# A change to a kernel

A Trainium2 kernel in Tile. Each change is traced through the code before it is run; then its result is given, and at the end why.

## The inputs

From the reference program:

~~~python
D_MODEL = 1024
BATCH = 1
SEQ = 512
DEPTH = 1
N_HEADS = 16
N_KV_HEADS = 2
GROUP = N_HEADS // N_KV_HEADS
HEAD_DIM = 64
WINDOW = 128
BLOCK = 128
ATTN_SCALE = 1.0 / math.sqrt(HEAD_DIM)
NEG_INF = -1e30
POOL_WINDOWS = (2, 4, 8, 16)
N_POOL_GROUPS = len(POOL_WINDOWS)
POOL_GROUP = 128
POOL_W = N_POOL_GROUPS * POOL_GROUP
Q_W = N_HEADS * HEAD_DIM
KV_W = N_KV_HEADS * HEAD_DIM
IN_W = Q_W + 2 * KV_W + POOL_W + 2 * D_MODEL
SPLITS = (Q_W, Q_W + KV_W, Q_W + 2 * KV_W, Q_W + 2 * KV_W + POOL_W, Q_W + 2 * KV_W + POOL_W + D_MODEL)
PEER_HEADS = 8
N_KEYS = 128
N_EXPERTS = N_KEYS * N_KEYS
D_KEY = 256
D_HALF = D_KEY // 2
PEER_TOPK = 16
PEER_CHUNK = 128
EPS = 1e-5
MIX_WIDTH = D_MODEL
ATTN_WIDTH = MIX_WIDTH // 2
ATTN_HEADS = ATTN_WIDTH // HEAD_DIM
SGU_WIDTH = MIX_WIDTH - ATTN_WIDTH
SGU_GROUP_DIM = 64
SGU_GROUPS = SGU_WIDTH // SGU_GROUP_DIM
SGU_CHUNK = 128
DILATED_PATTERNS = ((128, 1), (512, 4), (2048, 16))
BLOCK_Q = 128
ROPE_THETA = 500000.0
def setup_inputs(seed=0):
    out = dict(first_inputs(seed))
    for name, value in second_inputs(seed + 1).items():
        if name != "x":
            out[name + "_2"] = value
    return out
def setup_inputs(seed=0):
    import zlib
    import numpy as np
    out = dict(_drawn_inputs(seed))
    spreads = {}
    factors = {'attn_sinks': 5.386, 'sgu_ln_gain_2': 6.123, 'sgu_ln_bias_2': 33.727}
    for name, (base, spread) in spreads.items():
        noise = np.random.default_rng([zlib.crc32(name.encode()), seed]).standard_normal(out[name].shape)
        drawn = base * np.exp(spread * noise) if base else spread * noise
        out[name] = __import__('jax').numpy.asarray(drawn.astype(out[name].dtype))
    for name, factor in factors.items():
        out[name] = (out[name] * factor).astype(out[name].dtype)
    return out
~~~

## The kernel

This version passes the check below. Parts that the changes do not touch are left out, as marked.

~~~python
from contextlib import ExitStack
import numpy as np
import concourse.bass as bass
import concourse.tile as tile
from concourse import mybir
from concourse._compat import with_exitstack
F32 = mybir.dt.float32
F32R = mybir.dt.float32r
BF16 = mybir.dt.bfloat16
I32 = mybir.dt.int32
U32 = mybir.dt.uint32
AF = mybir.ActivationFunctionType
OP = mybir.AluOpType
AX = mybir.AxisListType
PSUM = bass.MemoryType.PSUM
S = 512
D = 1024
NT = S // 128
ND = D // 128
NEG = -1e30
NPARK = 68
NLEAD = 3
GATH = (0, 1, 2, 2)
PARKS = ((), (2, 2), (2, 2), (2, 2))
OGV = ((), (0, 2), (0, 2), (0, 2))
INV_FREQ = [1.0, 0.1939227432012558, 0.03760603070259094, 0.007292664609849453,
            0.0014142135623842478, 0.00027424818836152554, 5.3182957344688475e-05, 1.0313385246263351e-05]
TWO_PI = [6.28125, 0.0019378662109375, -2.562999725341797e-06, 3.968374517882012e-09]
PI_LO = 3.1415925
def row_bcast(ap, n):
    return bass.AP(tensor=ap.tensor, offset=ap.offset, ap=[[0, 128], [1, n]])
@with_exitstack
def body(ctx: ExitStack, tc: tile.TileContext, A: dict, out: bass.AP):
    nc = tc.nc
    V, SC, PE, GP, SY = nc.vector, nc.scalar, nc.tensor, nc.gpsimd, nc.sync
    const = ctx.enter_context(tc.tile_pool(name="const", bufs=1, reuse_waits="tile"))
    sm = ctx.enter_context(tc.tile_pool(name="sm", bufs=8, reuse_waits="tile"))
    ident = const.tile([128, 128], F32, name="ident")
    b_in = const.tile([128, 30], F32, name="b_in")
    pool_scale = const.tile([128, 4], F32, name="pool_scale")
    eps = const.tile([128, 2], F32, name="eps")
    V.memset(eps[:, 0:1], 1e-5)
    V.memset(eps[:, 1:2], 1e-6)
    def sqrt_ahead(after):
        w = sm.tile([128, 1], F32, name="warm", bufs=1)
        SC.activation(w, after, AF.Square)
        SC.activation(w, w, AF.Sqrt)
    sqrt_ahead(eps[:, 0:1])
    gn = ctx.enter_context(tc.tile_pool(name="gn", bufs=2, reuse_waits="tile"))
    def gain(name):
        g = gn.tile([128, D], F32, name="gain", tag="gain")
        SY.dma_start(g, row_bcast(A[name], D))
        return g
    def f(ap):
        return ap.bitcast(F32)
    def rstd_newton(var, which):
        w = sm.tile([128, 4], F32, name="nw")
        x, y, a, r = [w[:, k:k + 1] for k in range(4)]
        V.tensor_scalar(x, var, (1e-5, 1e-6)[which], None, op0=OP.add)
        V.tensor_scalar(a.bitcast(U32), x.bitcast(U32), 1, None, op0=OP.logical_shift_right)
        V.tensor_scalar(y.bitcast(U32), a.bitcast(U32), -1.0, 1597463007.0, op0=OP.mult, op1=OP.add)
        for c in (-3.0, -12.0, -768.0):
            V.scalar_tensor_tensor(a, x, y, y, op0=OP.mult, op1=OP.mult)
            V.scalar_tensor_tensor(y, a, c, y, op0=OP.add, op1=OP.mult)
        V.tensor_scalar(r, y, -1.0 / 8192.0, None, op0=OP.mult)
        return r
    def rstd_of(ss, n, which):
        sd = sm.tile([128, 1], F32, name="sd")
        SC.activation(sd, ss, AF.Sqrt, bias=eps[:, which:which + 1], scale=1.0 / n)
        r = sm.tile([128, 1], F32, name="rs")
        V.reciprocal(r, sd)
        return r
    def sumsq(junk_pool, x, n, scale=1.0):
        junk = junk_pool.tile([128, n], BF16, name="junk", tag="junk", bufs=1)
        ss = sm.tile([128, 1], F32, name="ss")
        SC.activation(junk, x, AF.Square, scale=scale, accum_out=ss)
        return ss
    def split_psum(ps, hi, lo, scale=None):
        if scale is None:
            SC.activation(hi, ps, AF.Copy)
            V.tensor_tensor(lo, ps, f(hi), op=OP.subtract)
        else:
            SC.activation(hi, ps, AF.Copy, scale=scale)
            V.scalar_tensor_tensor(lo, ps, scale, f(hi), op0=OP.mult, op1=OP.subtract)
    wps = []
    def wload(src, shape):
        pool = wps[-1]
        raw = pool.tile(shape, F32, name="wraw", tag="wraw", bufs=3)
        SY.dma_start(raw, src)
        hi = pool.tile(shape, F32R, name="whi", tag="whi")
        SC.activation(hi, raw, AF.Copy)
        lo = pool.tile(shape, F32R, name="wlo", tag="wlo")
        V.tensor_tensor(lo, raw, f(hi), op=OP.subtract)
        return hi, lo
    def mm3(ps, ah, al, bh, bl, start, stop):
        PE.matmul(ps, lhsT=ah, rhs=bh, start=start, stop=False)
        PE.matmul(ps, lhsT=ah, rhs=bl, start=False, stop=False)
        PE.matmul(ps, lhsT=al, rhs=bh, start=False, stop=stop)
    def to_feature(pst, xs_of, hi, lo, tiles=range(NT), nd=ND):
        for t in tiles:
            xs = xs_of(t)
            sl = slice(t * 128, (t + 1) * 128)
            for c in range(nd // 4):
                ps = pst.tile([128, 4, 128], F32, name="tr", tag="tr")
                for k in range(4):
                    d = 4 * c + k
                    PE.transpose(ps[:, k, :], xs[:, d * 128:(d + 1) * 128], ident)
                split_psum(ps, hi[:, 4 * c:4 * c + 4, sl], lo[:, 4 * c:4 * c + 4, sl])
    def fm_block(ps, wh, wl, xh, xl, nk):
        for k in range(nk):
            mm3(ps, wh[:, k, :], wl[:, k, :], xh[:, k, :], xl[:, k, :], k == 0, k == nk - 1)
    def halves(mm_pool, srcs, xh, xl, fill, parts=(0, 1)):
        ws = [wload(src, [128, ND, 128]) for src in srcs]
        pss = [mm_pool.tile([128, S], F32, name="mm", tag="mm") for _ in srcs]
        for part in parts:
            sl = slice(part * 256, part * 256 + 256)
            if part == parts[1]:
                fill()
            for (wh, wl), ps in zip(ws, pss):
                fm_block(ps[:, sl], wh, wl, xh[:, :, sl], xl[:, :, sl], ND)
        return pss
    def whole(x):
        return lambda k, sl: x[:, k, sl]
    def token_major(pools, wname, cols, nk, xh, xl, sink, lead=1, group=2, order=range(NT)):
        for n, c in enumerate(cols):
            pss = {t: p.tile([128, 512], F32, name="mm", tag="mm") for t, p in zip(order, pools)}
            kp0 = 0
            while kp0 < nk // 2:
                size = lead if n == 0 and kp0 == 0 else 1
                if kp0 + group >= nk // 2:
                    size = group
                kps = range(kp0, min(kp0 + size, nk // 2))
                ws = {kp: wload(A[wname][c, kp], [128, 2, 512]) for kp in kps}
                for t in order:
                    sl = slice(t * 128, (t + 1) * 128)
                    for kp in kps:
                        wh, wl = ws[kp]
                        for kk in range(2):
                            k = 2 * kp + kk
                            mm3(pss[t], xh(k, sl), xl(k, sl), wh[:, kk, :], wl[:, kk, :],
# ... lines 141 to 144 left out
    with ExitStack() as st:
        wps.append(st.enter_context(tc.tile_pool(name="wpa", bufs=3, reuse_waits="tile")))
        ft = st.enter_context(tc.tile_pool(name="ft", bufs=2, reuse_waits="tile"))
        zq = st.enter_context(tc.tile_pool(name="zq", bufs=1, reuse_waits="tile"))
        sgp = st.enter_context(tc.tile_pool(name="sgp", bufs=1, reuse_waits="tile"))
        pmm = st.enter_context(tc.tile_pool(name="pmm", bufs=3, space=PSUM, reuse_waits="tile"))
        pst = st.enter_context(tc.tile_pool(name="pst", bufs=2, space=PSUM, reuse_waits="tile"))
        xh = ft.tile([128, ND, S], F32R, name="xh", tag="fh")
        xl = ft.tile([128, ND, S], F32R, name="xl", tag="fl")
        poh = zq.tile([128, 4, S], F32R, name="poh")
        pol = zq.tile([128, 4, S], F32R, name="pol")
        first = {}
        with ExitStack() as s1:
            wk = s1.enter_context(tc.tile_pool(name="wkn", bufs=2, reuse_waits="tile"))
            xts = []
            for t in range(NT):
                xt = wk.tile([128, D], F32, name="xt", bufs=4)
# ... lines 162 to 166 left out
            def xs_of(t):
                xt = xts[t]
                r = rstd_of(sumsq(wk, xt, D), D, 0)
                xs = wk.tile([128, D], F32, name="xs")
                V.scalar_tensor_tensor(xs, xt, r, g_mix, op0=OP.mult, op1=OP.mult)
                return xs
# ... lines 173 to 177 left out
        def zblock(blk):
            if blk in first:
                return first.pop(blk)
            wh, wl = wload(A["w_in"][blk], [128, ND, 128])
            ps = pmm.tile([128, S], F32, name="mm", tag="mm")
            fm_block(ps, wh, wl, xh, xl, ND)
            return ps
        with ExitStack() as s1:
            psc = s1.enter_context(tc.tile_pool(name="psc", bufs=1, space=PSUM, reuse_waits="tile"))
            zp = s1.enter_context(tc.tile_pool(name="zp", bufs=1, reuse_waits="tile"))
            mask = zp.tile([128, 256], F32, name="mask")
            SY.dma_start(mask, A["mask_swa"])
            sink = zp.tile([128, 16], F32, name="sink")
            SY.dma_start(sink, row_bcast(A["attn_sinks"], 16))
            recip = zp.tile([128, 4, 16], F32, name="recip")
            SY.dma_start(recip, A["pool_recip"])
            qT = zp.tile([128, 8, S], F32, name="qT")
            kT = zp.tile([128, S], F32, name="kT")
            vT = zp.tile([128, S], F32, name="vT")
            vtok = zp.tile([128, NT, 128], F32, name="vtok")
# ... lines 198 to 204 left out
            tps = pst.tile([128, 4, 128], F32, name="tr", tag="tr")
# ... lines 206 to 208 left out
            with ExitStack() as s2:
                wk = s2.enter_context(tc.tile_pool(name="wkp", bufs=2, reuse_waits="tile"))
                wgr = wk.tile([128, 4, 128], F32, name="wgr", bufs=1)
                SY.dma_start(wgr, A["w_pool_grp"])
                wgh = wk.tile([128, 4, 128], F32R, name="wgh", bufs=1)
                wgl = wk.tile([128, 4, 128], F32R, name="wgl", bufs=1)
                split_psum(wgr, wgh, wgl)
                for j in range(4):
                    ps = zblock(10 + j)
                    p = wk.tile([128, 16 + S], F32, name="pz")
# ... lines 219 to 221 left out
                    for lv in range(j + 1):
                        nx = wk.tile([128, 16 + S], F32, name="pw")
# ... lines 224 to 226 left out
                    ad = wk.tile([128, S], F32, name="pad", bufs=1)
# ... lines 228 to 230 left out
                    ah = wk.tile([128, S], F32R, name="pah", bufs=1)
                    al = wk.tile([128, S], F32R, name="pal", bufs=1)
                    split_psum(ad, ah, al)
                    ps = psc.tile([128, S], F32, name="sc", tag="sc", bufs=2)
                    mm3(ps, wgh[:, j, :], wgl[:, j, :], ah, al, True, True)
                    split_psum(ps, poh[:, j, :], pol[:, j, :], pool_scale[:, j:j + 1])
            att = s1.enter_context(tc.tile_pool(name="att", bufs=2, reuse_waits="tile"))
            oh = ft.tile([128, ND, S], F32R, name="oh", tag="fh")
            ol = ft.tile([128, ND, S], F32R, name="ol", tag="fl")
            for i in range(NT):
                nk = 1 if i == 0 else 2
                k0 = (i + 1 - nk) * 128
                o = att.tile([128, D], F32, name="otok", bufs=1)
                for g in range(2):
                    sl = slice(64 * g, 64 * g + 64)
                    mx = sm.tile([128, 8], F32, name="mx")
                    sb = att.tile([128, 8, 256], F32, name="sb")
                    for h in range(8):
                        if h % 2 == 0:
                            sp2 = psc.tile([128, 2, 256], F32, name="sc", tag="sc", bufs=2)
# ... lines 251 to 257 left out
                    m = sm.tile([128, 8], F32, name="m")
                    V.tensor_tensor(m, mx, sk, op=OP.max)
                    es = sm.tile([128, 8], F32, name="es")
                    V.tensor_tensor(es, sk, m, op=OP.subtract)
                    SC.activation(es, es, AF.Exp)
                    nm = sm.tile([128, 8], F32, name="nm")
                    V.tensor_scalar(nm, m, -1.0, None, op0=OP.mult)
                    sums = sm.tile([128, 8], F32, name="sums")
# ... lines 266 to 270 left out
                    po = psc.tile([128, 8, 64], F32, name="pv", tag="pv")
                    for hp in range(4):
                        tp = pst.tile([128, 4, 128], F32, name="tr", tag="tr")
                        pt = att.tile([128, 4, 128], F32, name="pt")
# ... lines 275 to 291 left out
                for c in range(2):
                    tp = pst.tile([128, 4, 128], F32, name="tr", tag="tr")
# ... lines 294 to 298 left out
            for c in range(8):
                for w in range(2):
                    blk = 14 + 8 * w + c
                    ps = zblock(blk)
                    s_ = sgp.tile([128, S], F32, name=f"sg{w}{c}")
                    SC.activation(s_, ps, AF.Sigmoid, bias=b_in[:, blk:blk + 1])
                    gates.append(s_)
        resid = ctx.enter_context(tc.tile_pool(name="resid", bufs=1, side="right", reuse_waits="tile"))
        hres = resid.tile([128, NT, D], F32, name="hres")
        for t in range(NT):
            SY.dma_start(hres[:, t, :], A["x"][t * 128:(t + 1) * 128, :])
        with ExitStack() as s1:
            pmx = s1.enter_context(tc.tile_pool(name="pmx", bufs=2, space=PSUM, reuse_waits="tile"))
            mh = ft.tile([128, ND, S], F32R, name="mh", tag="fh")
            ml = ft.tile([128, ND, S], F32R, name="ml", tag="fl")
            for c in range(8):
                sg = gates[2 * c:2 * c + 2]
                wh, wl = wload(A["w_attn_up"][c], [128, ND, 128])
                ps = pmm.tile([128, S], F32, name="mm", tag="mm")
                fm_block(ps, wh, wl, oh, ol, ND)
                V.tensor_tensor(sg[0], sg[0], ps, op=OP.mult)
                wh, wl = wload(A["w_pool_up"][c], [128, 4, 128])
                ps = pmm.tile([128, S], F32, name="mm", tag="mm")
                fm_block(ps, wh, wl, poh, pol, 4)
                V.tensor_tensor(sg[1], sg[1], ps, op=OP.mult)
                V.tensor_tensor(sg[0], sg[0], sg[1], op=OP.add)
                split_psum(sg[0], mh[:, c, :], ml[:, c, :])
            def to_h(c, t, ps):
                sl = slice(c * 512, (c + 1) * 512)
                V.tensor_tensor(hres[:, t, sl], hres[:, t, sl], ps, op=OP.add)
            sqrt_ahead(sg[0][:, 0:1])
            token_major([pmm] * 3 + [pmx], "w_o", range(2), ND, whole(mh), whole(ml), to_h)
    with ExitStack() as st:
        wp = st.enter_context(tc.tile_pool(name="wpb", bufs=4, reuse_waits="tile"))
        wps.append(wp)
        keep = st.enter_context(tc.tile_pool(name="keep", bufs=1, reuse_waits="tile"))
        dram = st.enter_context(tc.tile_pool(name="dram", bufs=1, space=bass.MemoryType.DRAM))
        hp = st.enter_context(tc.tile_pool(name="hp", bufs=4, reuse_waits="tile"))
        gt = st.enter_context(tc.tile_pool(name="gt", bufs=4, reuse_waits="tile"))
        psh = st.enter_context(tc.tile_pool(name="psh", bufs=2, space=PSUM, reuse_waits="tile"))
        TD = S - 128
        TG = 16
        NG = TD // TG
        wdr = dram.tile([NG, 128, 128, TG], F32, name="wdr")
        park = dram.tile([max(NPARK, 1), 128, TD], F32, name="park")
        gff = gain("g_ffn")
        io = keep.tile([128, 128], F32, name="io")
        SY.dma_start(io, row_bcast(A["iota"], 128))
        xtok = keep.tile([128, D], F32, name="xtok")
        ix = keep.tile([128, 128], I32, name="ix")
        gw0 = keep.tile([128, 128], F32, name="gw0")
        xh = keep.tile([128, ND, S], F32R, name="x2h")
        xl = keep.tile([128, ND, S], F32R, name="x2l")
        mix = ExitStack()
        pmm = mix.enter_context(tc.tile_pool(name="pmm2", bufs=2, space=PSUM, reuse_waits="tile"))
        with ExitStack() as s1:
            wk = s1.enter_context(tc.tile_pool(name="wk2", bufs=2, reuse_waits="tile"))
            pst = s1.enter_context(tc.tile_pool(name="pst2", bufs=2, space=PSUM, reuse_waits="tile"))
            def xs_of(t):
                xt = hres[:, t, :]
                r = rstd_of(sumsq(wk, xt, D), D, 0)
                xs = xtok if t == 0 else wk.tile([128, D], F32, name="xs")
                V.scalar_tensor_tensor(xs, xt, r, gff, op0=OP.mult, op1=OP.mult)
                return xs
            to_feature(pst, xs_of, xh, xl, (0, 1))
            first = halves(pmm, [A["w_query"][0], A["w_query"][1]], xh, xl,
                           lambda: to_feature(pst, xs_of, xh, xl, (2, 3)))
        def h_block(n):
            uh, ul = wload(A["u_cols"][n], [128, ND, 128])
            ps = psh.tile([128, TD], F32, name="hps", tag="hps")
            fm_block(ps, uh, ul, xh[:, :, 128:], xl[:, :, 128:], ND)
            hg = hp.tile([128, TD], F32, name="hg", tag="hg")
            SC.activation(hg, ps, AF.Gelu)
            return hg
        def park_blocks():
            for n in range(NPARK):
                SY.dma_start(park[n], h_block(NLEAD + n))
                yield
        def gather_steps():
            a = keep.tile([128, 128], F32, name="ga")
            for h in range(8):
                hs = slice(16 * h, 16 * h + 16)
                for s_ in range(16 * h, 16 * h + 16):
                    u = gt.tile([128, D], F32, name="gu", tag="gu")
                    GP.indirect_dma_start(out=u, out_offset=None, in_=A["u_experts"],
                                          in_offset=bass.IndirectOffsetOnAxis(ap=ix[:, s_:s_ + 1], axis=0))
                    V.tensor_tensor_reduce(out=u, in0=u, in1=xtok, scale=1.0, scalar=0.0,
                                           op0=OP.mult, op1=OP.add, accum_out=a[:, s_:s_ + 1])
                    yield
                SC.activation(a[:, hs], a[:, hs], AF.Gelu)
                V.tensor_tensor(a[:, hs], a[:, hs], gw0[:, hs], op=OP.mult)
                for s_ in range(16 * h, 16 * h + 16):
                    v = gt.tile([128, D], F32, name="gv", tag="gu")
                    GP.indirect_dma_start(out=v, out_offset=None, in_=A["v_experts"],
                                          in_offset=bass.IndirectOffsetOnAxis(ap=ix[:, s_:s_ + 1], axis=0))
                    V.scalar_tensor_tensor(hres[:, 0, :], v, a[:, s_:s_ + 1], hres[:, 0, :],
                                           op0=OP.mult, op1=OP.add)
                    yield
        parks = park_blocks()
        gathers = gather_steps()
        def spread(gen, n):
            for _ in range(n):
                next(gen, None)
        with mix as s1:
            rt = s1.enter_context(tc.tile_pool(name="rt", bufs=1, reuse_waits="tile"))
            psc = s1.enter_context(tc.tile_pool(name="psc2", bufs=2, space=PSUM, reuse_waits="tile"))
            psw = s1.enter_context(tc.tile_pool(name="psw", bufs=2, space=PSUM, reuse_waits="tile"))
            sv = rt.tile([128, NT, 16, 16], F32, name="sv")
            si = rt.tile([128, NT, 16, 16], U32, name="si")
            fv = rt.tile([128, NT, 8, 16], F32, name="fv")
            fi = rt.tile([128, NT, 8, 16], U32, name="fi")
            def top16(vals, idx, src, work):
                V.max(vals[:, 0:8], src)
                V.max_index(idx[:, 0:8], vals[:, 0:8], src)
                V.match_replace(work, vals[:, 0:8], src, -3.0e38)
                V.max(vals[:, 8:16], work)
                V.max_index(idx[:, 8:16], vals[:, 8:16], work)
            for hp_ in range(16):
                if hp_ < len(first):
                    ps = first[hp_]
                else:
                    wh, wl = wload(A["w_query"][hp_], [128, ND, 128])
                    ps = pmm.tile([128, S], F32, name="mm", tag="mm")
                    fm_block(ps, wh, wl, xh, xl, ND)
                q2 = rt.tile([128, S], F32, name="q2", bufs=2)
                SC.activation(q2, ps, AF.Copy)
                sk = rt.tile([128, 128], F32, name="sk", bufs=2)
                SY.dma_start(sk, A["sub_keys"][hp_])
                ps = psc.tile([128, NT, 128], F32, name="sc", tag="sc")
                for t in range(NT):
                    PE.matmul(ps[:, t, :], lhsT=q2[:, t * 128:(t + 1) * 128], rhs=sk)
                sc = rt.tile([128, NT, 128], F32, name="rsc", bufs=3)
                SC.activation(sc, ps, AF.Copy)
                if hp_ % 2:
                    spread(parks, 1)
                for t in range(NT):
                    tmp = rt.tile([128, 128], F32, name="rtmp", bufs=2)
                    top16(sv[:, t, hp_, :], si[:, t, hp_, :], sc[:, t, :], tmp)
                if hp_ % 2 == 0:
                    continue
                h = hp_ // 2
                cand = rt.tile([128, NT, 112], F32, name="cand", bufs=2)
                V.tensor_tensor(cand[:, :, 0:64].rearrange("p t (a b) -> p t a b", b=16),
                                sv[:, :, hp_ - 1, 0:4, None].to_broadcast([128, NT, 4, 16]),
                                sv[:, :, hp_, None, :].to_broadcast([128, NT, 4, 16]), op=OP.add)
                V.tensor_tensor(cand[:, :, 64:112].rearrange("p t (a b) -> p t a b", b=4),
                                sv[:, :, hp_ - 1, 4:16, None].to_broadcast([128, NT, 12, 4]),
                                sv[:, :, hp_, None, 0:4].to_broadcast([128, NT, 12, 4]), op=OP.add)
                for t in range(NT):
                    ctmp = rt.tile([128, 112], F32, name="ctmp", bufs=2)
                    top16(fv[:, t, h, :], fi[:, t, h, :], cand[:, t, :], ctmp)
            def decode(t):
                sif = rt.tile([128, 16, 16], BF16, name="sif", bufs=2)
                V.tensor_copy(sif, si[:, t])
                fif = fi[:, t].rearrange("p h s -> p (h s)")
                over = rt.tile([128, 128], U32, name="over")
                V.tensor_scalar(over, fif, 64.0, -64.0, op0=OP.max, op1=OP.add)
                V.tensor_scalar(over, over, 2, None, op0=OP.logical_shift_right)
                V.scalar_tensor_tensor(fif, over, 12.0, fif, op0=OP.mult, op1=OP.add)
                sel = []
                for w in range(2):
                    spread(parks, 1)
                    ab = rt.tile([128, 128], U32, name=f"ab{w}")
                    if w == 0:
                        V.tensor_scalar(ab, fif, 4, None, op0=OP.logical_shift_right)
                    else:
                        V.tensor_scalar(ab, fif, 15, None, op0=OP.bitwise_and)
                    abf = rt.tile([128, 128], F32, name=f"abf{w}")
                    V.tensor_copy(abf, ab)
                    eq = rt.tile([128, 8, 16, 16], BF16, name="eq", bufs=2)
                    eqf = eq.rearrange("p h s a -> p (h s) a")
                    V.tensor_tensor(eqf, abf[:, :, None].to_broadcast([128, 128, 16]),
                                    io[:, None, 0:16].to_broadcast([128, 128, 16]), op=OP.is_equal)
                    src = sif.rearrange("p (h w) a -> p h w a", w=2)[:, :, w, None, :].to_broadcast([128, 8, 16, 16])
                    V.tensor_tensor(eq, eq, src, op=OP.mult)
                    for half in (8, 4, 2):
                        V.tensor_tensor(eqf[:, :, 0:half], eqf[:, :, 0:half], eqf[:, :, half:2 * half], op=OP.add)
                    sl_ = rt.tile([128, 128], F32, name=f"sel{w}")
                    V.tensor_tensor(sl_, eqf[:, :, 0], eqf[:, :, 1], op=OP.add)
                    sel.append(sl_)
                gw = gw0 if t == 0 else rt.tile([128, 128], F32, name="gw")
                g3 = gw.rearrange("p (h s) -> p h s", h=8)
                V.tensor_tensor(g3, fv[:, t], fv[:, t, :, 0:1].to_broadcast([128, 8, 16]), op=OP.subtract)
                SC.activation(gw, gw, AF.Exp)
                gs = sm.tile([128, 8], F32, name="gs")
                V.tensor_reduce(gs, g3, axis=AX.X, op=OP.add)
                V.reciprocal(gs, gs)
                V.tensor_tensor(g3, g3, gs[:, :, None].to_broadcast([128, 8, 16]), op=OP.mult)
                if t == 0:
                    ixf = rt.tile([128, 128], F32, name="ixf")
                    V.scalar_tensor_tensor(ixf, sel[0], 128.0, sel[1], op0=OP.mult, op1=OP.add)
                    V.tensor_copy(ix, ixf)
                    return None
                tp = psw.tile([128, 4, 128], F32, name="wps", tag="wps")
                for k, y in enumerate((sel[0], sel[1], gw)):
                    PE.transpose(tp[:, k, :], y, ident)
                sT = rt.tile([128, 3, 128], F32, name="sT", bufs=2)
                SC.activation(sT, tp[:, 0:3, :], AF.Copy)
                nT = rt.tile([128, 3, 128], F32, name="nT", bufs=2)
                SC.activation(nT, tp[:, 0:3, :], AF.Copy, scale=-1.0)
                return sT, nT
            def gate_matrix(t, sT, nT):
                for q in range(128 // TG):
                    stg = rt.tile([128, 128, TG], F32, name="stg", bufs=2)
                    for c in range(TG // 8):
                        t8 = q * TG + 8 * c
                        oj = rt.tile([128, 8, 128], F32, name="oj", bufs=2)
                        V.tensor_tensor(oj, io[:, None, :].to_broadcast([128, 8, 128]),
                                        sT[:, 1, t8:t8 + 8, None].to_broadcast([128, 8, 128]), op=OP.is_equal)
                        for e in range(2):
                            ps = psw.tile([128, 4, 128], F32, name="wps", tag="wps")
                            for k in range(4):
                                tok = t8 + 4 * e + k
                                og = rt.tile([128, 128], F32, name="og", bufs=4)
                                if k in OGV[t]:
                                    V.tensor_scalar(og, io, sT[:, 0, tok:tok + 1], sT[:, 2, tok:tok + 1],
                                                    op0=OP.is_equal, op1=OP.mult)
                                else:
                                    SC.activation(og, io, AF.Abs, bias=nT[:, 0, tok:tok + 1])
                                    SC.activation(og, og, AF.Relu, scale=nT[:, 2, tok:tok + 1],
                                                  bias=sT[:, 2, tok:tok + 1])
                                PE.matmul(ps[:, k, :], lhsT=oj[:, 4 * e + k, :], rhs=og)
                            o = 8 * c + 4 * e
                            SC.activation(stg[:, :, o:o + 4].rearrange("p i t -> p t i"), ps, AF.Copy)
                    SY.dma_start(wdr[(t - 1) * (128 // TG) + q], stg)
                    spread(parks, PARKS[t][q % 2])
                    spread(gathers, GATH[t])
            decode(0)
            ahead = {1: decode(1)}
            for t in range(1, NT):
                if t + 1 < NT:
                    ahead[t + 1] = decode(t + 1)
                gate_matrix(t, *ahead.pop(t))
            spread(parks, NPARK)
        dn = st.enter_context(tc.tile_pool(name="dn", bufs=2, reuse_waits="tile"))
        wd = st.enter_context(tc.tile_pool(name="wd", bufs=3, reuse_waits="tile"))
        psa = st.enter_context(tc.tile_pool(name="psa", bufs=1, space=PSUM, reuse_waits="tile"))
        acc = [[psa.tile([128, 512], F32, name=f"acc{t}{c}") for c in range(2)] for t in range(3)]
        def parked(n):
            return NLEAD <= n < NLEAD + NPARK
        raws, spl, hgs, hws, wts = {}, {}, {}, {}, {}
        def dload(kind, n):
            if n >= 128:
                return
            if kind == "u":
                if parked(n):
                    hg = hp.tile([128, TD], F32, name="hg", tag="hg")
                    SY.dma_start(hg, park[n - NLEAD])
                    hgs[n] = hg
                    return
                pool, src = wp, A["u_cols"][n].rearrange("p k j -> p (k j)")
            else:
                pool, src = wd, A["v_experts"][n * 128:(n + 1) * 128, :]
            raw = pool.tile([128, D], F32, name="wraw", tag="wraw", bufs=3)
            SY.dma_start(raw, src)
            raws[kind, n] = raw
        def dsplit(kind, n):
            if n >= 128 or (kind == "u" and parked(n)):
                return
            pool = wp if kind == "u" else wd
            raw = raws.pop((kind, n))
            hi = pool.tile([128, D], F32R, name="whi", tag="whi")
            SC.activation(hi, raw, AF.Copy)
            lo = pool.tile([128, D], F32R, name="wlo", tag="wlo")
            V.tensor_tensor(lo, raw, f(hi), op=OP.subtract)
            spl[kind, n] = hi, lo
        def wtile(g):
            if g < 16:
                wt = dn.tile([128, NG, 8, TG], F32, name="wt")
                SY.dma_start(wt, wdr[:, :, 8 * g:8 * g + 8, :].rearrange("g j i t -> j g i t"))
                wts[g] = wt
        def h_stage(n):
            if n >= 128:
                return
            if not parked(n):
                uh, ul = [y.rearrange("p (k j) -> p k j", k=ND) for y in spl.pop(("u", n))]
                ps = psh.tile([128, TD], F32, name="hps", tag="hps")
                fm_block(ps, uh, ul, xh[:, :, 128:], xl[:, :, 128:], ND)
                hg = hp.tile([128, TD], F32, name="hg", tag="hg")
                SC.activation(hg, ps, AF.Gelu)
            else:
                hg = hgs.pop(n)
            hw = dn.tile([128, TD], F32, name="hw")
            V.tensor_tensor(hw.rearrange("p (g t) -> p g t", g=NG), hg.rearrange("p (g t) -> p g t", g=NG),
                            wts[n // 8][:, :, n % 8, :], op=OP.mult)
            hh = dn.tile([128, TD], F32R, name="hh", bufs=4)
            hl = dn.tile([128, TD], F32R, name="hl", bufs=4)
            split_psum(hw, hh, hl)
            hws[n] = hh, hl
        tail = {}
        def v_stage(n):
            hh, hl = hws.pop(n)
            vh, vl = spl.pop(("v", n))
            if n >= 125:
                tail[n] = hh, hl, vh, vl
            for t in range(3 if n < 125 else 0):
                sl = slice(t * 128, (t + 1) * 128)
                for c in range(2):
                    cs = slice(c * 512, (c + 1) * 512)
                    mm3(acc[t][c], hh[:, sl], hl[:, sl], vh[:, cs], vl[:, cs], n == 0, n == 127)
        with tc.manual_schedule():
            for m in range(NLEAD):
                dload("u", m)
            wtile(0)
            for m in range(3):
                dload("v", m)
            dload("u", NLEAD)
            for m in range(NLEAD):
                dsplit("u", m)
            for m in range(2):
                dsplit("v", m)
            for m in range(NLEAD):
                h_stage(m)
            done = 0
            for n in range(128):
                if n % 8 == 0:
                    wtile(n // 8 + 1)
                dload("v", n + 3)
                if n + 3 > NLEAD:
                    dload("u", n + 3)
                if n + 2 >= NLEAD:
                    dsplit("u", n + 2)
                dsplit("v", n + 2)
                want = int(min(n + 1, 71) * 1.1 + max(n - 70, 0) * 2.5)
                spread(gathers, (want - done) // 2)
                if n + 1 >= NLEAD:
                    h_stage(n + 1)
                v_stage(n)
                spread(gathers, want - done - (want - done) // 2)
                done = want
            for t in range(3):
                sl = slice(t * 128, (t + 1) * 128)
                for n in range(125, 128):
                    hh, hl, vh, vl = tail[n]
                    for c in range(2):
                        cs = slice(c * 512, (c + 1) * 512)
                        mm3(acc[t][c], hh[:, sl], hl[:, sl], vh[:, cs], vl[:, cs], False, n == 127)
            spread(gathers, 256)
        for t in range(3):
            for c in range(2):
                cs = slice(c * 512, (c + 1) * 512)
                V.tensor_tensor(hres[:, t + 1, cs], hres[:, t + 1, cs], acc[t][c], op=OP.add)
    with ExitStack() as st:
        wps.append(st.enter_context(tc.tile_pool(name="wpc", bufs=4, reuse_waits="tile")))
        def xs_norm(wk, t, g):
            xt = hres[:, t, :]
            r = rstd_of(sumsq(wk, xt, D), D, 1)
            xs = wk.tile([128, D], F32, name="xs")
            V.scalar_tensor_tensor(xs, xt, r, g, op0=OP.mult, op1=OP.mult)
            return xs
        with ExitStack() as s2:
            ft = s2.enter_context(tc.tile_pool(name="ft3", bufs=1, side="right", reuse_waits="tile"))
            tk = s2.enter_context(tc.tile_pool(name="tk3", bufs=1, side="right", reuse_waits="tile"))
            wk = s2.enter_context(tc.tile_pool(name="wk3", bufs=2, side="right", reuse_waits="tile"))
            pmm = s2.enter_context(tc.tile_pool(name="pmm3", bufs=4, space=PSUM, reuse_waits="tile"))
            pst = s2.enter_context(tc.tile_pool(name="pst3", bufs=2, space=PSUM, reuse_waits="tile"))
            psc = s2.enter_context(tc.tile_pool(name="psc3", bufs=1, space=PSUM, reuse_waits="tile"))
            mask = tk.tile([128, 512], F32, name="mask_d")
            SY.dma_start(mask, A["mask_dil"])
            wsT = tk.tile([128, 8, 128], F32, name="wsT")
# ... lines 659 to 661 left out
            bsp = tk.tile([128, 8], F32, name="bsp")
            SY.dma_start(bsp, A["b_sp"])
            pos_i = tk.tile([128, NT], I32, name="pos_i")
            SY.dma_start(pos_i, A["positions"])
            pos = tk.tile([128, NT], F32, name="pos")
            V.tensor_copy(pos, pos_i)
            ang = tk.tile([128, NT, 8], F32, name="ang")
            for j in range(8):
                V.tensor_scalar(ang[:, :, j], pos, INV_FREQ[j], None, op0=OP.mult)
            kk = tk.tile([128, NT, 8], F32, name="kk")
# ... lines 672 to 677 left out
            sin = tk.tile([128, NT, 1, 8], F32, name="sin")
            cos = tk.tile([128, NT, 1, 8], F32, name="cos")
            SC.activation(sin[:, :, 0, :], ang, AF.Sin)
            an = tk.tile([128, NT, 8], F32, name="an")
# ... lines 682 to 685 left out
            xh = ft.tile([128, ND, S], F32R, name="x3h", tag="xh")
            xl = ft.tile([128, ND, S], F32R, name="x3l", tag="xl")
            with tc.tile_pool(name="wkx", bufs=2, reuse_waits="tile") as wkx:
                gfin = gain("ln_final_g")
                gpre = gain("g_pre2")
                def xs_final(t):
                    xt = hres[:, t, :]
                    r = rstd_of(sumsq(wkx, xt, D), D, 0)
                    V.scalar_tensor_tensor(xt, xt, r, gfin, op0=OP.mult, op1=OP.mult)
                    return xs_norm(wkx, t, gpre)
                to_feature(pst, xs_final, xh, xl)
            gln = gain("g_ln2")
            qk_T = [tk.tile([128, 4, S], F32, name=f"qkT{w}", tag=f"qkT{w}") for w in range(2)]
            va = tk.tile([128, NT, 512], F32, name="va")
            gu = tk.tile([128, NT, 512], F32, name="gu")
            gv = tk.tile([128, NT, 512], F32, name="gv")
            s3 = s2.enter_context(ExitStack())
            att = s3.enter_context(tc.tile_pool(name="att3", bufs=2, reuse_waits="tile"))
            def proj(c, t, ps):
                if c < 2:
                    q = wk.tile([128, 8, 64], F32, name="qtok", tag="qtok")
# ... lines 707 to 711 left out
                    r1 = wk.tile([128, 8, 8], F32, name="r1", bufs=1)
                    r2 = wk.tile([128, 8, 8], F32, name="r2", bufs=1)
                    r3 = wk.tile([128, 8, 8], F32, name="r3", bufs=1)
                    r4 = wk.tile([128, 8, 8], F32, name="r4", bufs=1)
# ... lines 716 to 721 left out
                    tp = pst.tile([128, 4, 128], F32, name="tr", tag="tr")
# ... lines 723 to 732 left out
                else:
                    y = gv[:, t, :]
                    SC.activation(y, ps, AF.Gelu)
                    st_ = sm.tile([128, 6], F32, name="bst")
                    V.bn_stats(st_, y)
                    ag = sm.tile([128, 2], F32, name="bag")
# ... lines 739 to 744 left out
            ch = [ft.tile([128, 4, S], F32R, name="ca")]
            cl = [ft.tile([128, 4, S], F32R, name="cb")]
            gcat = gain("g_cat2")
            def half_feature(y, t, k0):
                xs = wk.tile([128, 512], F32, name="xs2", tag="qtok")
                if k0 == 0:
                    r = rstd_newton(sumsq(wk, y, 512, 512 ** -0.5), 1)
                else:
                    r = rstd_of(sumsq(wk, y, 512), 512, 1)
                V.scalar_tensor_tensor(xs, y, r, gcat[:, k0 * 128:k0 * 128 + 512], op0=OP.mult, op1=OP.mult)
                ps = pst.tile([128, 4, 128], F32, name="tr", tag="tr")
                for k in range(4):
                    PE.transpose(ps[:, k, :], xs[:, k * 128:(k + 1) * 128], ident)
                sl = slice(t * 128, (t + 1) * 128)
                split_psum(ps, ch[k0 // 4][:, :, sl], cl[k0 // 4][:, :, sl])
            def scores(t):
                N = (t + 1) * 128
                sb = att.tile([128, 8, 512 if t % 2 else 384], F32, name="sb", tag=f"sb{t % 2}", bufs=1)
                mx = sm.tile([128, 8], F32, name="mx")
                for h in range(8):
                    sl = slice(64 * (h % 2), 64 * (h % 2) + 64)
                    sp = psc.tile([128, 512], F32, name="sc", tag="sc")
# ... lines 767 to 769 left out
                nm = sm.tile([128, 8], F32, name="nm")
                V.tensor_scalar(nm, mx, -1.0, None, op0=OP.mult)
                sums = sm.tile([128, 8], F32, name="sums")
# ... lines 773 to 777 left out
            def values(t, sb, sums):
                nk = t + 1
                o = att.tile([128, 512], F32, name="otok", bufs=1)
                po = psc.tile([128, 8, 64], F32, name="pv", tag="pv")
                for h in range(8):
                    tp = pst.tile([128, 4, 128], F32, name="tr", tag="tr")
                    for k in range(nk):
                        PE.transpose(tp[:, k, :], sb[:, h, k * 128:(k + 1) * 128], ident)
                    pt = att.tile([128, 4, 128], F32, name="pt")
# ... lines 787 to 796 left out
            def spatial():
                for g in range(8):
                    ps = psc.tile([128, NT, 64], F32, name="sc", tag="sc")
                    sl = slice(64 * g, 64 * g + 64)
                    PE.matmul(ps, lhsT=wsT[:, g, :], rhs=gv[:, :, sl])
                    SC.activation(gv[:, :, sl], ps, AF.Identity, bias=bsp[:, g:g + 1])
# ... lines 803 to 813 left out
            ch.append(tk.tile([128, 4, S], F32R, name="cc", tag="qkT0"))
            cl.append(tk.tile([128, 4, S], F32R, name="cd", tag="qkT1"))
# ... lines 816 to 819 left out
            yt = ft.tile([128, NT, D], F32, name="yt", tag="xh")
            x4 = st.enter_context(tc.tile_pool(name="x4", bufs=1, reuse_waits="tile"))
            x4h = x4.tile([128, ND, S], F32R, name="x4h", tag="x4h")
            x4l = x4.tile([128, ND, S], F32R, name="x4l")
            def to_y(c, t, ps):
                SC.activation(yt[:, t, c * 512:(c + 1) * 512], ps, AF.Copy)
                if c == 1:
                    r = rstd_of(sumsq(wk, yt[:, t, :], D), D, 1)
                    V.scalar_tensor_tensor(yt[:, t, :], yt[:, t, :], r, gpm, op0=OP.mult, op1=OP.mult)
                    V.tensor_tensor(hres[:, t, :], hres[:, t, :], yt[:, t, :], op=OP.add)
                    r = rstd_of(sumsq(wk, hres[:, t, :], D), D, 1)
                    V.scalar_tensor_tensor(yt[:, t, :], hres[:, t, :], r, gpf, op0=OP.mult, op1=OP.mult)
                    if t > 1:
                        to_feature(pst, lambda t: yt[:, t, :], x4h, x4l, (t,))
# ... lines 834 to 836 left out
            sg01 = gn.tile([128, 2, S], F32, name="sg01", tag="gain")
# ... lines 838 to 840 left out
        with ExitStack() as s2:
            wk = s2.enter_context(tc.tile_pool(name="wk4", bufs=2, reuse_waits="tile"))
            ft = s2.enter_context(tc.tile_pool(name="ft4", bufs=1, reuse_waits="tile"))
            pmm = s2.enter_context(tc.tile_pool(name="pmm4", bufs=8, space=PSUM, reuse_waits="tile"))
            def fblock(w, c):
                wh, wl = wload(A[w][c], [128, ND, 128])
                ps = pmm.tile([128, S], F32, name="mm", tag="mm")
                fm_block(ps, wh, wl, x4h, x4l, ND)
                return ps
            gpf = gain("post_ffn")
            fh = ft.tile([128, 22, S], F32R, name="fh")
            fl = ft.tile([128, 22, S], F32R, name="fl")
            for c in range(22):
                if c < 2:
                    sg = sg01[:, c, :]
                else:
                    ps = fblock("w_gate", c)
                    sg = wk.tile([128, S], F32, name="sg")
# ... lines 859 to 862 left out
            yf = x4.tile([128, NT, D], F32, name="yf", tag="x4h")
            def to_f(c, t, ps):
                SC.activation(yf[:, t, c * 512:(c + 1) * 512], ps, AF.Copy)
                if c == 1:
                    r = rstd_of(sumsq(wk, yf[:, t, :], D), D, 1)
                    V.scalar_tensor_tensor(yf[:, t, :], yf[:, t, :], r, gpf, op0=OP.mult, op1=OP.mult)
                    V.tensor_tensor(yf[:, t, :], yf[:, t, :], hres[:, t, :], op=OP.add)
                    SY.dma_start(out[t * 128:(t + 1) * 128, :], yf[:, t, :])
            token_major([pmm] * 4, "w_down", range(2), 22, whole(fh), whole(fl), to_f)
def _cols(w):
    k, n = w.shape
    return np.ascontiguousarray(w.reshape(k // 128, 128, n // 128, 128).transpose(2, 1, 0, 3))
def _rows(w):
    k, n = w.shape
    return np.ascontiguousarray(w.reshape(k // 256, 2, 128, n // 512, 512).transpose(3, 0, 2, 1, 4))
def _part(v):
    return np.ascontiguousarray(v.reshape(-1, 128).T)
def prepare(I):
    I = {k: np.asarray(v) for k, v in I.items()}
    A = {}
# ... lines 883 to 927 left out
def kernel(**inputs):
# ... lines 929 to 932 left out
    for name, a in prepare(inputs).items():
        arrays[f"in_{name}_dram"] = a
        aps[name] = nc.dram_tensor(f"in_{name}_dram", a.shape, mybir.dt.from_np(a.dtype), kind="ExternalInput").ap()
    out = nc.dram_tensor("out_0_dram", (S, D), F32, kind="ExternalOutput").ap()
# ... lines 937 to 941 left out
~~~

## The check

Each version is built for the chip and then run in the instruction-level simulator with its race detector on. The run must end, and the outputs must be finite and agree with the reference within bounds. A version can fail by a data race, a semaphore race, a deadlock, NaN or inf, wrong values, a read of memory that it has not written, or a refusal by the build. The simulator fills memory that was never written with NaN and refuses most reads of bytes that still belong to an earlier tile. Tile gives a tile its slot at its first write; tiles of one tag take their slots in the order in which the code first writes them, while other ready work may be reordered; a deadlock over slots is found when the kernel is built.

## Change 1, to the kernel above

~~~diff
--- before.py
+++ after.py
@@ -22,6 +22,8 @@
 NLEAD = 3
 GATH = (0, 1, 2, 2)
 PARKS = ((), (2, 2), (2, 2), (2, 2))
+PARKQ = (1, 1)
+DECODE = {(1, 1): 0, (1, 4): 2, (2, 3): 3}
 OGV = ((), (0, 2), (0, 2), (0, 2))
 INV_FREQ = [1.0, 0.1939227432012558, 0.03760603070259094, 0.007292664609849453,
             0.0014142135623842478, 0.00027424818836152554, 5.3182957344688475e-05, 1.0313385246263351e-05]
@@ -429,8 +431,7 @@
                     PE.matmul(ps[:, t, :], lhsT=q2[:, t * 128:(t + 1) * 128], rhs=sk)
                 sc = rt.tile([128, NT, 128], F32, name="rsc", bufs=3)
                 SC.activation(sc, ps, AF.Copy)
-                if hp_ % 2:
-                    spread(parks, 1)
+                spread(parks, PARKQ[hp_ % 2])
                 for t in range(NT):
                     tmp = rt.tile([128, 128], F32, name="rtmp", bufs=2)
                     top16(sv[:, t, hp_, :], si[:, t, hp_, :], sc[:, t, :], tmp)
@@ -497,8 +498,8 @@
                 nT = rt.tile([128, 3, 128], F32, name="nT", bufs=2)
                 SC.activation(nT, tp[:, 0:3, :], AF.Copy, scale=-1.0)
                 return sT, nT
-            def gate_matrix(t, sT, nT):
-                for q in range(128 // TG):
+            def gate_matrix(t, q, sT, nT):
+                if 1:
                     stg = rt.tile([128, 128, TG], F32, name="stg", bufs=2)
                     for c in range(TG // 8):
                         t8 = q * TG + 8 * c
@@ -522,13 +523,15 @@
                             SC.activation(stg[:, :, o:o + 4].rearrange("p i t -> p t i"), ps, AF.Copy)
                     SY.dma_start(wdr[(t - 1) * (128 // TG) + q], stg)
                     spread(parks, PARKS[t][q % 2])
-                    spread(gathers, GATH[t])
-            decode(0)
+                    if 0 in ahead:
+                        spread(gathers, GATH[t])
             ahead = {1: decode(1)}
             for t in range(1, NT):
-                if t + 1 < NT:
-                    ahead[t + 1] = decode(t + 1)
-                gate_matrix(t, *ahead.pop(t))
+                for q in range(128 // TG):
+                    if (t, q) in DECODE:
+                        n = DECODE[t, q]
+                        ahead[n] = decode(n)
+                    gate_matrix(t, q, *ahead[t])
             spread(parks, NPARK)
         dn = st.enter_context(tc.tile_pool(name="dn", bufs=2, reuse_waits="tile"))
         wd = st.enter_context(tc.tile_pool(name="wd", bufs=3, reuse_waits="tile"))
~~~

### Trace

1. The diff, in order.
   - Constants: `PARKQ = (1, 1)` and `DECODE`, mapping (t, q) to the token tile to decode.
   - Query loop: `spread(parks, PARKQ[hp_ % 2])` runs on every `hp_` instead of odd ones. It touches tags `wraw`, `whi`, `wlo`, `hps`, `hg` and DRAM `park`.
   - `gate_matrix(t, q, sT, nT)` handles one q instead of eight. It touches `stg`, `oj`, `og`, `wps`, `wdr`.
   - The gathers are conditional on `0 in ahead`. This touches `gu`, `ga`, `ix`, `gw0`, `hres[:, 0, :]`.
   - The leading `decode(0)` is removed. `decode(0)`, `decode(2)`, `decode(3)` are now called inside the t, q loop, and `ahead[t]` replaces `ahead.pop(t)`. This touches the single-buffer tags `over`, `ab*`, `abf*`, `sel*`, `gw`, `ixf` and the double-buffer tags `sif`, `eq`, `sT`, `nT`.

2. Names. Does `gate_matrix` see `ahead` before it is bound? It is a closure name of `body`. `ahead = {1: decode(1)}` runs before the first call, and `decode` itself never reads it. The new `n` and `q` in `body` are plain loop locals; `h_block(n)`, `spread(gen, n)`, `dload(kind, n)` and `park_blocks` bind their own n. In the later `for n in range(128)`, n is rebound. No printed nested function relies on a free n or q.

3. Park counts. The query loop now advances the generator 16 times rather than 8. Four decodes add two each, which is 8, and the gate loop adds 2 × 8 × 3 = 48. The sum is 72 against `NPARK = 68`, where it was 64 with 4 left for `spread(parks, NPARK)`. Does the excess run past the end of `park`? The generator is bounded by `for n in range(NPARK)`, so index 67 is last, and `next(gen, None)` absorbs the four surplus calls. Blocks 3 to 70 are all stored exactly once, as `parked(n)` later assumes.

4. The extra parks at even `hp_`. At `hp_ = 0` a block reads `xh[:, :, 128:]`. Are tiles 2 and 3 there? `halves` calls `fill()` before its second part, and that runs `to_feature` for (2, 3). `halves` returned before the query loop begins, so every column 128 to 511 has a writer earlier in code.

5. Can the extra park close a cycle of slots at even `hp_`? The sequence at `hp_ = 2` is: query `wload`, `mm` tile, `q2`, `sk`, `sc` tile, `rsc`, then the park's `wload`, `hps`, `hg` and store. The park's weights are consumed by `fm_block` into `hps`, whose two slots are released by the Gelu; `hg` has four slots, released by the store into `park`. None of these waits on a later query tile. The query at `hp_ = 3` takes the next `whi` after the park's, a slot whose reader is an earlier matmul. Edges point backwards only. The banks are `psh` 2, `pmm2` 2, `psc2` 2, `psw` 2, eight in all, unchanged.

6. Decode schedule by hand. Before the loop: decode(1). At (1,0): no decode, gate uses `ahead[1]`. At (1,1): decode(0), `ahead[0] = None`. At (1,4): decode(2). At (2,0): `ahead[2]` exists. At (2,3): decode(3). At (3,0): `ahead[3]` exists. At (3,7): the last gate. No key is missing, and `*ahead[t]` never unpacks the None, since t starts at 1.

7. `sT` and `nT`, two slots each. decode(1) takes the first, decode(2) the second, decode(3) the first again. Is tile 1's table still needed at (2,3)? Its last readers are in `gate_matrix(1, 7, ...)`, written before (2,0). They release it without needing decode(3). The second slot holds tile 2's table through (2,7), undisturbed. decode(0) returns before allocating either.

8. Does holding `ahead[1]` in the dictionary keep the slot occupied? Release depends on the tile's accessors, not on a Python reference. The printed `wts[g] = wt` also keeps references to more than two tiles of a `bufs=2` tag, so reference lifetime is no obstacle there either.

9. Single-buffer decode tiles. decode(1) writes `sel0`, `sel1`, `gw`; the three transposes into `tp` read them before decode(0) takes `sel0` and `sel1`. decode(0) uses `gw0` for its gate and reads `sel0`, `sel1` into `ixf`; then decode(2) may take them. decode(2)'s `gw` follows decode(1)'s, whose reader is its transpose. Each reader precedes the next tile's first write in code and depends on nothing later.

10. `psw` in the middle of the gate stream. At (1,4) decode(2) takes one `wps` slot between the last tile of q = 3 and the first of q = 4. Could `tp` wait on a gate tile that waits on it? The slot it needs is freed by the ScalarE copy into `stg`, whose inputs come from `sT` of tile 1. `stg` needs its earlier DMA to `wdr`. None needs decode(2). `tp` itself is freed by the `sT` and `nT` copies. Every `tp` slice 0 to 2 is written and only `tp[:, 0:3, :]` is read.

11. In-place data: `fif` changes `fi[:, t]` once per t, with all four tiles still decoded exactly once. `fv[:, t]` and `si[:, t]` are per tile. Their writers finish in the query loop, so the order 1, 0, 2, 3 yields the same values.

12. Gathers. Could a gather read `ix` unwritten? At (1,0) `0 in ahead` is false, so `ga` and the first `gu` are not even created. At (1,1) decode(0) has traced `V.tensor_copy(ix, ixf)` before the first `indirect_dma_start`, giving a tracked read after write. `gw0` is normalised there too, before its use after 16 steps. `xtok` comes from `to_feature`.

13. Gather counts: 7 + 16 + 16 = 39 instead of 40. The manual loop reaches want = int(78.1 + 142.5) = 220, total 259, at least the 256 yields; `spread(gathers, 256)` would cover any rest. In the manual order each `gu` is still consumed by the VectorE instruction traced directly after its DMA, so shifting by one step creates no hold across trips. `hres[:, 0, :]` is finished before the last section.

14. `wdr`: the index `(t - 1) * 8 + q` covers 0 to 23 once, and `NG = 384 / 16 = 24`. `wtile` reads them after. Space does not grow; no tile shape or buffer count changed. No new kind of operand appears.

15. Forecast. The riskiest new access is the gather's read of `ix` after the late decode(0); `if 0 in ahead` closes it. Next is the reuse of the first `sT` slot by decode(3), closed by tile 1's last gate at (1,7). The omitted lines do not bear on these places. No fault was found, so a pass is expected.

Verdict before the run: it passes the check (chance of passing: 93 in 100).

### Result

The version passed the check.

## Why change 1 passed

A near version failed with a data race:

~~~text
RaceCondition: Single-core race (core 0)
READ(ix_2811) without proper synchronization with prior op WRITE(mh_2079) which is Activation instruction #199, but this READ is only synchronized with Activation instructions through #195.
Prior Instruction I-2464 : ACT Activation wait:S[DVE_49]>=271 out=[dt.float32r@mh_2079_set+3072:[[4096, 128], [1, 512]]] in=[dt.float32@sg06_1964_set:[[512, 128], [1, 512]], 0, 1, 0] func=ActivationFunctionType.Copy  update:S[Activation_49]++1
[cut]
~~~

From that version to this one:

~~~diff
--- before.py
+++ after.py
@@ -524,5 +524,6 @@
                     SY.dma_start(wdr[(t - 1) * (128 // TG) + q], stg)
                     spread(parks, PARKS[t][q % 2])
-                    spread(gathers, GATH[t])
+                    if 0 in ahead:
+                        spread(gathers, GATH[t])
             ahead = {1: decode(1)}
             for t in range(1, NT):
~~~

The easiest break is the move of `decode(0)` from before the gate loop to (t, q) = (1, 1). It is the only writer of `ix`, through `V.tensor_copy(ix, ixf)`, while `gather_steps` uses `ix` as the offsets of `GP.indirect_dma_start`. At (1, 0) `ahead` holds only key 1, so `if 0 in ahead` skips the gathers. At (1, 1) the decode is traced first, and the first gather then follows a write of `ix` that Tile can order it after. `gw0` is finished in the same call.

The near version lacks that condition, so `GATH[1]` = 1 starts a gather at (1, 0) with no write of `ix` before it in the code. The message names `READ(ix_2811)` against `WRITE(mh_2079)`, ScalarE instruction #199, with the read synchronized only through #195. The bytes had belonged to `mh`, and with no write of `ix` no dependency carried the wait. The reader's line is cut; a gather is likely, since only gathers read `ix`. Values gathered from those bytes: not run.

The deciding rule comes from code and message together: the write that makes the read safe must be traced before the read.

The other moves hold: each `DECODE` entry precedes the first use of `ahead[t]`, and the park generator stops at `NPARK`.

On a chip. No chip run of this version is shown, and a pass in the simulator leaves that open.

The trace in hindsight. The forecast was right. Step 12 decided it: at (1, 0) the condition is false, and `ix` is written at (1, 1) before the first gather. The near version's race confirms that this was the risk. The recounts agree: 16 + 8 + 48 = 72 park calls for 68 blocks, 7 + 16 + 16 = 39 early gathers, and 39 + 220 = 259 against 256 yields. The pass settles, for the check, the slot doubts of steps 5, 7, 9 and 10. No step rested on left-out lines.

To carry over. When a producer such as `decode(0)` is moved into the loop that also advances a consuming generator, run the first trips by hand and check that the write of each index tile is traced before the generator's first read of it.
